# A change to a kernel

A Trainium2 kernel in Tile. Each change is traced through the code before it is run; then its result is given, and at the end why.

## The inputs

From the reference program:

~~~python
D_MODEL = 1024
BATCH = 1
SEQ = 512
DEPTH = 2
POOL_GROUPS = 4
POOL_GROUP_DIM = D_MODEL // 16
POOL_WIDTH = POOL_GROUPS * POOL_GROUP_DIM
POOL_WINDOWS = (2, 4, 8, 16)
MLA_HEADS = 8
MLA_NOPE_DIM = D_MODEL // 16
MLA_ROPE_DIM = D_MODEL // 32
MLA_V_DIM = D_MODEL // 16
MLA_Q_RANK = 3 * D_MODEL // 8
MLA_KV_RANK = D_MODEL // 4
MLA_QK_DIM = MLA_NOPE_DIM + MLA_ROPE_DIM
MLA_WIDTH = MLA_HEADS * MLA_V_DIM
ROPE_THETA = 10000.0
Q_BLOCK = 128
LRU_WIDTH = D_MODEL // 4
LRU_HEADS = 4
LRU_HEAD_DIM = LRU_WIDTH // LRU_HEADS
CONV_WIDTH = 4
LRU_C = 8.0
N_BRANCH = 3
D_FF = 4 * D_MODEL
EPS = 1e-6
IN_POOL_END = POOL_WIDTH
IN_Q_END = IN_POOL_END + MLA_Q_RANK
IN_KV_END = IN_Q_END + MLA_KV_RANK + MLA_ROPE_DIM
IN_LRU_END = IN_KV_END + LRU_WIDTH
IN_COLS = IN_LRU_END + N_BRANCH * D_MODEL
kernel_name = "hybrid_pool_mla_rglru_gated"
~~~

The reference program's inputs, by name, type and shape:

~~~text
x: float32 [1, 512, 1024]
g_mix: float32 [2, 1024]
w_in: float32 [2, 1024, 4256]
w_pool_grp: float32 [2, 4, 64, 64]
pool_scale: float32 [2, 256]
w_pool_proj: float32 [2, 256, 1024]
g_q: float32 [2, 384]
w_q_up: float32 [2, 384, 768]
g_kv: float32 [2, 256]
w_kv_up: float32 [2, 256, 1024]
w_mla_o: float32 [2, 512, 1024]
conv_w: float32 [2, 4, 256]
conv_b: float32 [2, 256]
w_lru_a: float32 [2, 4, 64, 64]
b_lru_a: float32 [2, 256]
w_lru_x: float32 [2, 4, 64, 64]
b_lru_x: float32 [2, 256]
lru_lambda: float32 [2, 256]
w_lru_proj: float32 [2, 256, 1024]
b_gate: float32 [2, 3072]
w_out: float32 [2, 1024, 1024]
g_ffn: float32 [2, 1024]
w_ff1: float32 [2, 1024, 4096]
w_ff2: float32 [2, 4096, 1024]
g_final: float32 [1024]
~~~

## The kernel

This version passes the check below.

~~~python
from contextlib import ExitStack
import numpy as np
import concourse.bass as bass
import concourse.tile as tile
from concourse import mybir
from concourse._compat import with_exitstack
F32 = mybir.dt.float32
F32R = mybir.dt.float32r
AF = mybir.ActivationFunctionType
ALU = mybir.AluOpType
PSUM = bass.MemoryType.PSUM
P = 128
D = 1024
S = 512
L = 2
KB = D // P
NH = 8
NOPE = 64
ROPE = 32
DV = 64
QR = 384
KVR = 256
LRU = 256
POOL = 256
FF = 4096
EPS = 1e-6
ROPE_THETA = 10000.0
QK_SCALE = float((NOPE + ROPE) ** -0.5)
NEG = -1.0e30
HALVES = 2
FB = FF // P // HALVES
C_CKV, C_KR, C_QL, C_LRU, C_POOL = 0, 2, 3, 6, 8
C_K, C_V, C_SMALL, C_Q, C_MIX = 10, 11, 12, 13, 17
C_OUT = C_MIX + 4 * KB
C_FF = C_OUT + KB
FF_STEP = FB + 2 * KB
NCH = C_FF + HALVES * FF_STEP
V_GMIX, V_GQ, V_GKV, V_PSC, V_CW, V_CB = 0, 8, 11, 13, 15, 23
V_BA, V_BX, V_BG, V_LAM, V_GFF = 25, 27, 29, 53, 55
NV = 63
NVEC = L * NV + KB
K_CSE, K_CSO, K_MASK, K_ID, K_ONE, K_ROT, K_CNT, K_INV = 0, 512, 1024, 1536, 1664, 1792, 1920, 1952
NCONST = 1954
@with_exitstack
def trunk(ctx: ExitStack, tc, x_in, wts, vecs, consts, out):
    nc = tc.nc
    pool = lambda name, bufs=1, **kw: ctx.enter_context(tc.tile_pool(name=name, bufs=bufs, **kw))
    const = pool("const")
    xpool = pool("xpool")
    xsp = pool("xsp")
    wpool = pool("wpool")
    tmpp = pool("tmpp")
    ps = pool("ps", space=PSUM)
    def f(ap):
        return ap.bitcast(F32)
    cst = const.tile([P, NCONST], F32, name="cst")
    vec = const.tile([P, NVEC], F32, name="vec")
    x = xpool.tile([P, KB, S], F32, name="x")
    cse, cso = cst[:, K_CSE:K_CSE + S], cst[:, K_CSO:K_CSO + S]
    mask = cst[:, K_MASK:K_MASK + S]
    ident = cst[:, K_ID:K_ID + P]
    ones = const.tile([P, P], F32R, name="ones")
    rot = const.tile([P, P], F32R, name="rot")
    epst = const.tile([P, 1], F32, name="epst")
    hb = const.tile([P, L, 28], F32, name="hb")
    sp4 = const.tile([P, L, 2], F32, name="sp4")
    nsp4 = const.tile([P, L, 2], F32, name="nsp4")
    def vcol(l, c, n=1):
        return vec[:, l * NV + c:l * NV + c + n]
    def acc(name, tag="acc", bufs=3):
        return ps.tile([P, S], F32, tag=tag, bufs=bufs, name=name)
    def tmp(name, dt=F32):
        return tmpp.tile([P, S], dt, tag="tmp", bufs=6, name=name)
    def matmuls(dst, terms):
        n = len(terms)
        for i, (a, b) in enumerate(terms):
            nc.tensor.matmul(dst, lhsT=a, rhs=b, start=(i == 0), stop=(i == n - 1))
    def three(ah, al, bh, bl):
        return [(ah, bh), (ah, bl), (al, bh)]
    loaded = {}
    def load(l, c, cols=1024, off=0):
        raw = wpool.tile([P, 1024], F32, tag="raw", bufs=3, name=f"raw{l}_{c}")
        nc.sync.dma_start(raw[:, :cols], wts[l, c, :, off:off + cols])
        return raw
    def chunk(l, c, cols=1024, off=0):
        raw = loaded.pop((l, c), None)
        if raw is None:
            raw = load(l, c, cols, off)
        hi = wpool.tile([P, 1024], F32R, tag="whi", bufs=2, name=f"whi{l}_{c}")
        lo = wpool.tile([P, 1024], F32R, tag="wlo", bufs=2, name=f"wlo{l}_{c}")
        nc.scalar.copy(hi[:, :cols], raw[:, :cols])
        nc.vector.tensor_tensor(lo[:, :cols], raw[:, :cols], f(hi[:, :cols]), op=ALU.subtract)
        return hi, lo
    def blk(t, k):
        return t[:, k * P:(k + 1) * P]
    def dense(dst, w, acts, off=0):
        terms = []
        for k, (h, lo_) in enumerate(acts):
            terms += three(blk(w[0], off + k), blk(w[1], off + k), h, lo_)
        matmuls(dst, terms)
    def split(src, hi, lo, scale=None):
        if scale is None:
            nc.scalar.copy(hi, src)
            nc.vector.tensor_tensor(lo, src, f(hi), op=ALU.subtract)
        else:
            nc.scalar.activation(hi, src, AF.Copy, scale=scale)
            nc.vector.scalar_tensor_tensor(lo, src, scale, f(hi), op0=ALU.mult, op1=ALU.subtract)
    def sumsq(blocks, name):
        s = tmpp.tile([P, S], F32, tag="ssq", bufs=2, name=f"ssq{name}")
        for i, b in enumerate(blocks):
            if i == 0:
                nc.scalar.activation(s, b, AF.Square)
            else:
                q = tmp(f"sq{name}{i}")
                nc.scalar.activation(q, b, AF.Square)
                nc.gpsimd.tensor_tensor(s, s, q, op=ALU.add)
        return s
    def rsqrt_mean(s, n, dst, name):
        h, lo = tmp(f"nh{name}", F32R), tmp(f"nl{name}", F32R)
        split(s, h, lo)
        tot = acc(f"tot{name}", "o", 1)
        matmuls(tot, [(ones, h), (ones, lo)])
        y, t = tmp(f"ny{name}"), tmp(f"nt{name}")
        nc.scalar.activation(y, tot, AF.Abs_reciprocal_sqrt, bias=epst, scale=1.0 / n)
        nc.scalar.activation(t, y, AF.Square)
        nc.vector.scalar_tensor_tensor(t, tot, n * EPS, t, op0=ALU.add, op1=ALU.mult)
        nc.vector.tensor_scalar(t, t, -0.5 / n, 1.5, op0=ALU.mult, op1=ALU.add)
        nc.vector.tensor_tensor(dst, y, t, op=ALU.mult)
    def sumsq_x(name):
        return sumsq([x[:, k, :] for k in range(KB)], name)
    def norm_x(name, r, s):
        rsqrt_mean(s, D, r, name)
    def rstd_tile(name):
        return tmpp.tile([P, S], F32, tag="rstd", bufs=2, name=f"rstd{name}")
    def gained(l, col, name):
        res = []
        for k in range(KB):
            h = xsp.tile([P, S], F32R, tag="xh", bufs=KB, name=f"xh{name}{k}")
            lo = xsp.tile([P, S], F32R, tag="xl", bufs=KB, name=f"xl{name}{k}")
            split(x[:, k, :], h, lo, vcol(l, col + k))
            res.append((h, lo))
        return res
    def setup():
        nc.scalar.dma_start(vec, vecs)
        nc.sync.dma_start(x[:, 0, :], x_in[0])
        loaded[0, 0] = load(0, 0)
        for k in range(1, KB):
            nc.sync.dma_start(x[:, k, :], x_in[k])
        loaded[0, 1] = load(0, 1)
        nc.sync.dma_start(cst, consts)
        nc.vector.memset(epst, EPS)
        nc.vector.memset(f(ones), 1.0)
    def setup_late():
        nc.vector.tensor_copy(rot, cst[:, K_ROT:K_ROT + P])
    def setup_vectors():
        for l in range(L):
            nc.vector.tensor_scalar(hb[:, l, :], vcol(l, V_BA, 28), 0.5, None, op0=ALU.mult)
        lam = const.tile([P, L, 2], F32, name="lam")
        for l in range(L):
            nc.vector.tensor_copy(lam[:, l, :], vcol(l, V_LAM, 2))
        z = const.tile([P, L, 2], F32, name="z")
        r = const.tile([P, L, 2], F32, name="r")
        s2 = const.tile([P, L, 2], F32, name="s2")
        pl = const.tile([P, L, 2], F32, name="pl")
        nc.scalar.activation(z, lam, AF.Abs)
        nc.scalar.activation(z, z, AF.Exp, scale=-1.0)
        nc.vector.tensor_scalar(r, z, 2.0, None, op0=ALU.add)
        nc.vector.reciprocal(r, r)
        nc.vector.tensor_tensor(z, z, r, op=ALU.mult)
        nc.vector.tensor_tensor(s2, z, z, op=ALU.mult)
        nc.vector.tensor_scalar(pl, s2, 1.0 / 15.0, 1.0 / 13.0, op0=ALU.mult, op1=ALU.add)
        for d in (11.0, 9.0, 7.0, 5.0, 3.0, 1.0):
            nc.vector.tensor_tensor(pl, pl, s2, op=ALU.mult)
            nc.vector.tensor_scalar(pl, pl, 1.0 / d, None, op0=ALU.add)
        nc.vector.tensor_tensor(pl, pl, z, op=ALU.mult)
        nc.vector.tensor_scalar(lam, lam, -1.0, 0.0, op0=ALU.mult, op1=ALU.max)
        nc.vector.tensor_scalar(pl, pl, 8.0, None, op0=ALU.mult)
        nc.vector.scalar_tensor_tensor(sp4, lam, 4.0, pl, op0=ALU.mult, op1=ALU.add)
        nc.vector.tensor_scalar(nsp4, sp4, -1.0, None, op0=ALU.mult)
    def mixer(l, mix, rstd, ssq, xs):
        ot = [tuple(mix.tile([P, S], F32R, tag="ot", bufs=8, name=f"ot{l}_{p}{c}") for c in "hl") for p in range(4)]
        ly = [tuple(mix.tile([P, S], F32R, tag="ly", bufs=4, name=f"ly{l}_{b}{c}") for c in "hl") for b in range(2)]
        py = [tuple(mix.tile([P, S], F32R, tag="py", bufs=4, name=f"py{l}_{b}{c}") for c in "hl") for b in range(2)]
        with ExitStack() as st:
            at = st.enter_context(tc.tile_pool(name=f"at{l}", bufs=1))
            def project(c):
                a = acc(f"in{l}_{c}")
                dense(a, chunk(l, c), xs)
                return a
            def scaled(a, dst):
                nc.vector.tensor_tensor(dst, a, rstd, op=ALU.mult)
            def latent_in(a, tag, b):
                z = at.tile([P, S], F32, tag="z", bufs=7, name=f"z{tag}{l}_{b}")
                scaled(a, z)
                return z
            def latent_norm(zs, gcol, width, tag):
                n = len(zs)
                r = tmp(f"r{tag}{l}")
                rsqrt_mean(sumsq(zs, f"{tag}{l}"), width, r, f"{tag}{l}")
                res = []
                for b in range(n):
                    h = at.tile([P, S], F32R, tag=tag, bufs=2 * n, name=f"{tag}h{l}_{b}")
                    lo = at.tile([P, S], F32R, tag=tag, bufs=2 * n, name=f"{tag}l{l}_{b}")
                    nc.vector.tensor_tensor(zs[b], zs[b], r, op=ALU.mult)
                    split(zs[b], h, lo, vcol(l, gcol + b))
                    res.append((h, lo))
                return res
            a0, a1 = project(C_CKV), project(C_CKV + 1)
            norm_x(f"m{l}", rstd, ssq)
            if l == 0:
                setup_late()
                setup_vectors()
            zc = [latent_in(a0, "ckv", 0), latent_in(a1, "ckv", 1)]
            kra = project(C_KR)
            kr = tmp(f"kr{l}")
            scaled(kra, kr)
            zq = [latent_in(project(C_QL), "ql", 0)]
            ckv = latent_norm(zc, V_GKV, KVR, "ckv")
            nc.vector.tensor_tensor(kr, kr, cso, op=ALU.mult)
            krh, krl = tmp(f"krh{l}", F32R), tmp(f"krl{l}", F32R)
            split(kr, krh, krl)
            zq.append(latent_in(project(C_QL + 1), "ql", 1))
            kt = [tuple(at.tile([P, S], F32R, name=f"kt{l}_{e}{c}") for c in "hl") for e in range(2)]
            nope = [slice(0, 64), slice(64, 128)]
            rope = [slice(64, 128), slice(0, 64)]
            kra = acc(f"kra{l}", "o", 1)
            matmuls(kra, [(rot, krh), (rot, krl)])
            for e in range(2):
                r = rope[e]
                split(kra[r], kt[e][0][r], kt[e][1][r])
            zq.append(latent_in(project(C_QL + 2), "ql", 2))
            def lru_tile(name, dt=F32):
                return at.tile([P, S], dt, tag="v", bufs=8, name=name)
            def lru_in(b):
                z = at.tile([P, S + 8], F32, tag="e", bufs=5, name=f"lz{l}_{b}")
                nc.vector.memset(z[:, 0:8], 0.0)
                scaled(project(C_LRU + b), z[:, 8:])
                u = at.tile([P, S], F32, tag="z", bufs=7, name=f"lu{l}_{b}")
                cw = lambda j: vcol(l, V_CW + 2 * j + b)
                nc.vector.tensor_scalar(u, z[:, 8:8 + S], cw(3), vcol(l, V_CB + b), op0=ALU.mult, op1=ALU.add)
                for j in (2, 1, 0):
                    o = 8 - (3 - j)
                    nc.vector.scalar_tensor_tensor(u, z[:, o:o + S], cw(j), u, op0=ALU.mult, op1=ALU.add)
                return u
            def lru(b, u):
                uh, ul = tmp(f"uh{l}_{b}", F32R), tmp(f"ul{l}_{b}", F32R)
                split(u, uh, ul)
                ra, rx = acc(f"ra{l}_{b}", "s", 2), acc(f"rx{l}_{b}", "s", 2)
                dense(ra, small, [(uh, ul)], b)
                dense(rx, small, [(uh, ul)], 2 + b)
                tr, ti = lru_tile(f"tr{l}_{b}"), lru_tile(f"ti{l}_{b}")
                nc.scalar.activation(tr, ra, AF.Tanh, bias=hb[:, l, b:b + 1], scale=0.5)
                nc.scalar.activation(ti, rx, AF.Tanh, bias=hb[:, l, 2 + b:3 + b], scale=0.5)
                av, th = lru_tile(f"av{l}_{b}"), lru_tile(f"th{l}_{b}")
                sc, ns = sp4[:, l, b:b + 1], nsp4[:, l, b:b + 1]
                nc.scalar.activation(av, tr, AF.Exp, bias=ns, scale=ns)
                nc.scalar.activation(th, tr, AF.Tanh, bias=sc, scale=sc)
                nc.vector.tensor_scalar(tr, th, 1.0, None, op0=ALU.add)
                nc.vector.reciprocal(tr, tr)
                nc.vector.tensor_tensor(th, th, tr, op=ALU.mult)
                nc.scalar.activation(th, th, AF.Sqrt, scale=0.5)
                nc.vector.scalar_tensor_tensor(ti, ti, 1.0, u, op0=ALU.add, op1=ALU.mult)
                nc.vector.tensor_tensor(th, th, ti, op=ALU.mult)
                nc.vector.tensor_tensor_scan(u, av, th, 0.0, op0=ALU.mult, op1=ALU.add)
                split(u, *ly[b])
            def pool_in(b):
                z = at.tile([P, S + 8], F32, tag="e", bufs=5, name=f"pz{l}_{b}")
                nc.gpsimd.memset(z[:, 0:8], 0.0)
                scaled(project(C_POOL + b), z[:, 8:])
                wins = (1, 2) if b == 0 else (1, 2, 4, 8)
                cur = z
                for n, w in enumerate(wins):
                    part = slice(64, 128) if n == len(wins) - 1 else slice(0, 128)
                    nxt = at.tile([P, S + 8], F32, tag="e", bufs=5, name=f"win{l}_{b}{n}")
                    if n < len(wins) - 1:
                        nc.gpsimd.memset(nxt[:, 0:8], 0.0)
                    else:
                        nc.gpsimd.tensor_copy(nxt[0:64, 8:], cur[0:64, 8:])
                    nc.gpsimd.tensor_tensor(nxt[part, 8:], cur[part, 8:], cur[part, 8 - w:8 - w + S], op=ALU.add)
                    cur = nxt
                cnt = cst[:, K_CNT + 16 * b:K_CNT + 16 * b + 16]
                nc.gpsimd.tensor_tensor(cur[:, 8:24], cur[:, 8:24], cnt, op=ALU.mult)
                m = tmp(f"pm{l}_{b}")
                nc.vector.scalar_tensor_tensor(m, cur[:, 8:], cst[:, K_INV + b:K_INV + b + 1], z[:, 8:],
                                               op0=ALU.mult, op1=ALU.subtract)
                split(m, *py[b])
            def pool_out(b):
                w = chunk(l, C_SMALL, 128, 512 + b * P)
                a = acc(f"pa{l}_{b}", "o", 1)
                dense(a, w, [py[b]])
                split(a, *py[b], vcol(l, V_PSC + b))
            small = tuple(lru_tile(f"small{l}{c}", F32R) for c in "hl")
            split(load(l, C_SMALL, 512)[:, :512], *small)
            u0 = lru_in(0)
            qlat = latent_norm(zq, V_GQ, QR, "ql")
            u1 = lru_in(1)
            pool_in(0)
            lru(0, u0)
            pool_in(1)
            lru(1, u1)
            wv = chunk(l, C_V)
            v = []
            for t in range(4):
                a = acc(f"va{l}_{t}")
                terms = []
                for k in range(2):
                    h, lo = ckv[k]
                    terms += three(blk(h, t), blk(lo, t), wv[0][:, k * S:(k + 1) * S], wv[1][:, k * S:(k + 1) * S])
                matmuls(a, terms)
                vv = tuple(at.tile([P, S], F32R, tag="v", bufs=8, name=f"v{l}_{t}{c}") for c in "hl")
                split(a, *vv)
                v.append(vv)
            wk = chunk(l, C_K)
            pt = [at.tile([P, 13, P], F32R, name=f"pt{l}{c}") for c in "hl"]
            for c in range(2):
                nc.vector.memset(f(pt[c][:, 11, :]), 0.0)
            for h in range(NH):
                if h in (1, 2):
                    pool_out(h - 1)
                e, pr = h % 2, h // 2
                if e == 0:
                    wq = chunk(l, C_Q + pr, 768)
                    a = acc(f"ka{l}_{pr}")
                    dense(a, wk, ckv, 2 * pr)
                    for o in range(2):
                        r = nope[o]
                        split(a[r], kt[o][0][r], kt[o][1][r])
                a = acc(f"qa{l}_{h}")
                dense(a, wq, qlat, 3 * e)
                q = tmp(f"q{l}_{h}")
                nc.vector.tensor_tensor(q, a, cso if e else cse, op=ALU.mult)
                qh, ql = (at.tile([P, S], F32R, tag="z", bufs=7, name=f"qt{l}_{h}{c}") for c in "hl")
                split(q, qh, ql)
                kh, kl = kt[e]
                stat = at.tile([P, 8], F32, tag="stat", bufs=3, name=f"stat{l}_{h}")
                probs = []
                for i in range(4):
                    n, nn = (i + 1) * P, max((i + 1) * P, 256)
                    sc = ps.tile([P, S], F32, tag="s", bufs=2, name=f"s{l}_{h}{i}")
                    matmuls(sc[:, :nn], three(blk(qh, i), blk(ql, i), kh[:, :nn], kl[:, :nn]))
                    p = at.tile([P, S + 8], F32, tag="e", bufs=5, name=f"p{l}_{h}{i}")
                    nc.vector.tensor_tensor_reduce(
                        out=p[:, :n], in0=sc[:, :n], in1=mask[:, S - n:], op0=ALU.add, op1=ALU.min,
                        scale=-QK_SCALE, scalar=3.0e38, accum_out=stat[:, i:i + 1])
                    nc.scalar.activation(p[:, :n], p[:, :n], AF.Exp, bias=stat[:, i:i + 1], scale=-1.0,
                                         accum_out=stat[:, 4 + i:5 + i])
                    nc.vector.reciprocal(stat[:, 4 + i:5 + i], stat[:, 4 + i:5 + i])
                    nc.vector.tensor_scalar(p[:, :n], p[:, :n], stat[:, 4 + i:5 + i], None, op0=ALU.mult)
                    probs.append(p)
                for i in range(4):
                    n = i + 1
                    tp = ps.tile([P, 4, P], F32, tag="t", bufs=2, name=f"t{l}_{h}{i}")
                    for j in range(n):
                        nc.tensor.transpose(tp[:, j, :], blk(probs[i], j), ident)
                    dst = [pt[c][:, i:i + 3 * i + 1:3, :] for c in range(2)]
                    split(tp[:, :n, :], *dst)
                o = ps.tile([P, S], F32, tag="o", bufs=1, name=f"o{l}_{h}")
                cols = slice(pr * P, (pr + 1) * P)
                for j in range(4):
                    q0 = min(j, 2)
                    rh, rl = (pt[c][:, 3 * j + q0:3 * j + 4, :] for c in range(2))
                    for m, (aa, bb) in enumerate(three(v[j][0][:, cols], v[j][1][:, cols], rh, rl)):
                        nc.tensor.matmul(o[:, q0 * P:], lhsT=aa, rhs=bb, start=(j == 0 and m == 0), stop=(j == 3 and m == 2))
                r = nope[e]
                split(o[r], ot[pr][0][r], ot[pr][1][r])
        return py, ot, ly
    def merge(l, mg, rstd, xs, branches):
        res = []
        for j in range(KB):
            gates = []
            for b in range(3):
                a = acc(f"ga{l}_{j}{b}")
                dense(a, chunk(l, C_MIX + 4 * j + b), xs)
                g = tmp(f"g{l}_{j}{b}")
                nc.vector.tensor_tensor(g, a, rstd, op=ALU.mult)
                nc.scalar.activation(g, g, AF.Tanh, bias=hb[:, l, 4 + 8 * b + j:5 + 8 * b + j], scale=0.5)
                gates.append(g)
            w = chunk(l, C_MIX + 4 * j + 3)
            off = 0
            for b, br in enumerate(branches):
                a = acc(f"pj{l}_{j}{b}")
                dense(a, w, br, off)
                off += len(br)
                nc.vector.scalar_tensor_tensor(gates[b], gates[b], 1.0, a, op0=ALU.add, op1=ALU.mult)
            nc.gpsimd.tensor_tensor(gates[0], gates[0], gates[1], op=ALU.add)
            nc.gpsimd.tensor_tensor(gates[0], gates[0], gates[2], op=ALU.add)
            h = mg.tile([P, S], F32R, tag="mgh", bufs=KB, name=f"mgh{l}_{j}")
            lo = mg.tile([P, S], F32R, tag="mgl", bufs=KB, name=f"mgl{l}_{j}")
            split(gates[0], h, lo, 0.5)
            res.append((h, lo))
        return res
    def add_x(j, a):
        nc.vector.tensor_tensor(x[:, j, :], x[:, j, :], a, op=ALU.add)
    setup()
    for l in range(L):
        xs = gained(l, V_GMIX, f"m{l}")
        rstd, ssq = rstd_tile(f"m{l}"), sumsq_x(f"m{l}")
        with ExitStack() as st:
            mix = st.enter_context(tc.tile_pool(name=f"mix{l}", bufs=1))
            branches = mixer(l, mix, rstd, ssq, xs)
            with ExitStack() as st2:
                mg = st2.enter_context(tc.tile_pool(name=f"mg{l}", bufs=1))
                merged = merge(l, mg, rstd, xs, branches)
                for j in range(KB):
                    a = acc(f"wo{l}_{j}")
                    dense(a, chunk(l, C_OUT + j), merged)
                    add_x(j, a)
        xs = gained(l, V_GFF, f"f{l}")
        rstd, ssq = rstd_tile(f"f{l}"), sumsq_x(f"f{l}")
        with ExitStack() as st:
            ffp = st.enter_context(tc.tile_pool(name=f"ff{l}", bufs=1))
            for hf in range(HALVES):
                base = C_FF + hf * FF_STEP
                act = []
                first = acc(f"f1{l}_{hf}0")
                dense(first, chunk(l, base), xs)
                if hf == 0:
                    norm_x(f"f{l}", rstd, ssq)
                for m in range(FB):
                    a = first
                    if m:
                        a = acc(f"f1{l}_{hf}{m}")
                        dense(a, chunk(l, base + m), xs)
                    t = tmp(f"ft{l}_{hf}{m}")
                    nc.vector.scalar_tensor_tensor(t, a, 0.0, rstd, op0=ALU.max, op1=ALU.mult)
                    h = ffp.tile([P, S], F32R, tag="ah", bufs=FB + 2, name=f"ah{l}_{hf}{m}")
                    lo = ffp.tile([P, S], F32R, tag="al", bufs=FB + 2, name=f"al{l}_{hf}{m}")
                    nc.scalar.activation(h, t, AF.Square)
                    nc.gpsimd.tensor_tensor(t, t, t, op=ALU.mult)
                    nc.vector.tensor_tensor(lo, t, f(h), op=ALU.subtract)
                    act.append((h, lo))
                for j in range(KB):
                    a = acc(f"f2{l}_{hf}{j}")
                    w0 = chunk(l, base + FB + 2 * j)
                    w1 = chunk(l, base + FB + 2 * j + 1)
                    terms = []
                    for k in range(FB):
                        w, kk = (w0, k) if k < 8 else (w1, k - 8)
                        terms += three(blk(w[0], kk), blk(w[1], kk), *act[k])
                    matmuls(a, terms)
                    add_x(j, a)
    rstd = rstd_tile("fin")
    norm_x("fin", rstd, sumsq_x("fin"))
    for k in range(KB):
        y = tmp(f"y{k}")
        nc.vector.scalar_tensor_tensor(y, x[:, k, :], vec[:, L * NV + k:L * NV + k + 1], rstd, op0=ALU.mult, op1=ALU.mult)
        nc.sync.dma_start(out[k], y)
def _blocks(w):
    k, m = w.shape
    return w.reshape(k // P, P, m // P, P).transpose(2, 1, 0, 3).reshape(m // P, P, k)
def _pack_weights(a):
    f = np.float32
    wts = np.zeros((L, NCH, P, 1024), f)
    o_q = POOL
    o_kv = o_q + QR
    o_kr = o_kv + KVR
    o_lru = o_kr + ROPE
    o_g = o_lru + LRU
    half = ROPE // 2
    for l in range(L):
        w = a["w_in"][l]
        kr = w[:, o_kr:o_lru]
        ks = np.concatenate([kr[:, half:], kr[:, :half]], 1)
        wi = np.concatenate([w[:, o_kv:o_kr], kr, ks, kr, ks, w[:, o_q:o_kv], w[:, o_lru:o_g], w[:, :o_q]], 1)
        wts[l, :10] = _blocks(wi)
        kv = a["w_kv_up"][l].reshape(KVR, NH, NOPE + DV)
        wts[l, C_K] = _blocks(kv[:, :, :NOPE].reshape(KVR, NH * NOPE)).transpose(1, 0, 2).reshape(P, 1024)
        wts[l, C_V] = kv[:, :, NOPE:].reshape(2, P, NH * DV).transpose(1, 0, 2).reshape(P, 1024)
        sm = wts[l, C_SMALL]
        for n, name in enumerate(("w_lru_a", "w_lru_x", "w_pool_grp")):
            for g in range(4):
                c = (2 * n + g // 2) * P + (g % 2) * 64
                sm[(g % 2) * 64:(g % 2) * 64 + 64, c:c + 64] = a[name][l, g]
        wq = a["w_q_up"][l].reshape(QR, NH, NOPE + ROPE)
        for h in range(NH):
            n_, r_ = wq[:, h, :NOPE], wq[:, h, NOPE:]
            s_ = np.concatenate([r_[:, half:], r_[:, :half]], 1)
            b = _blocks(np.concatenate([r_, s_, n_] if h % 2 else [n_, r_, s_], 1))
            wts[l, C_Q + h // 2, :, (h % 2) * QR:(h % 2 + 1) * QR] = b[0]
        gb = _blocks(w[:, o_g:])
        pp, mo, lp = (_blocks(a[n][l]) for n in ("w_pool_proj", "w_mla_o", "w_lru_proj"))
        for j in range(KB):
            for b in range(3):
                wts[l, C_MIX + 4 * j + b] = gb[8 * b + j]
            wts[l, C_MIX + 4 * j + 3] = np.concatenate([pp[j], mo[j], lp[j]], 1)
        wts[l, C_OUT:C_OUT + KB] = _blocks(a["w_out"][l])
        f1 = _blocks(a["w_ff1"][l])
        f2 = _blocks(a["w_ff2"][l])
        for hf in range(HALVES):
            base = C_FF + hf * FF_STEP
            wts[l, base:base + FB] = f1[hf * FB:(hf + 1) * FB]
            part = f2[:, :, hf * FB * P:(hf + 1) * FB * P]
            for j in range(KB):
                wts[l, base + FB + 2 * j] = part[j, :, :1024]
                wts[l, base + FB + 2 * j + 1] = part[j, :, 1024:]
    return wts
def _pack_vectors(a):
    vec = np.zeros((P, NVEC), np.float32)
    def put(c, v):
        n = v.size // P
        vec[:, c:c + n] = v.reshape(n, P).T
    for l in range(L):
        o = l * NV
        for c, name in ((V_GMIX, "g_mix"), (V_GQ, "g_q"), (V_GKV, "g_kv"), (V_PSC, "pool_scale"), (V_CW, "conv_w"),
                        (V_CB, "conv_b"), (V_BA, "b_lru_a"), (V_BX, "b_lru_x"), (V_BG, "b_gate"),
                        (V_LAM, "lru_lambda"), (V_GFF, "g_ffn")):
            put(o + c, a[name][l])
    put(L * NV, a["g_final"])
    return vec
def _constants():
    f = np.float32
    c = np.zeros((P, NCONST), f)
    inv = np.power(f(ROPE_THETA), -np.arange(0, ROPE, 2, dtype=f) / f(ROPE)).astype(f)
    ang = (np.arange(S, dtype=f)[:, None] * inv[None, :]).astype(f).astype(np.float64)
    cos, sin = np.cos(ang).T, np.sin(ang).T
    cs = np.concatenate([cos, cos, -sin, sin], 0)
    c[:, K_CSE:K_CSE + S] = np.concatenate([np.ones((64, S)), cs], 0)
    c[:, K_CSO:K_CSO + S] = np.concatenate([cs, np.ones((64, S))], 0)
    q, k = np.arange(P)[:, None], np.arange(P)[None, :]
    c[:, K_MASK + S - P:K_MASK + S] = np.where(k <= q, 0.0, NEG)
    c[:, K_ID:K_ID + P] = np.eye(P)
    c[:, K_ONE:K_ONE + P] = 1.0
    c[:, K_ROT:K_ROT + P] = (q < 64) & (q % 32 == k % 32)
    win = np.repeat(np.array([[2, 4], [8, 16]]), 64, axis=1)
    for b in range(2):
        w = win[b][:, None]
        t = np.arange(16)[None, :]
        c[:, K_CNT + 16 * b:K_CNT + 16 * b + 16] = w / np.minimum(t + 1, w)
        c[:, K_INV + b] = 1.0 / win[b]
    return c
def kernel(**inputs):
    import concourse.bacc as bacc
    from concourse.bass_utils import run_bass_kernel_spmd
    a = {k: np.asarray(v) for k, v in inputs.items()}
    arrays = {
        "x_in": np.ascontiguousarray(a["x"][0].T).reshape(KB, P, S),
        "wts": _pack_weights(a),
        "vecs": _pack_vectors(a),
        "consts": _constants(),
    }
    nc = bacc.Bacc("TRN2", target_bir_lowering=False, num_devices=1, dynamic_dma_scratch_size=1024)
    args = [nc.dram_tensor(n, v.shape, F32, kind="ExternalInput").ap() for n, v in arrays.items()]
    args.append(nc.dram_tensor("out", (KB, P, S), F32, kind="ExternalOutput").ap())
    with tile.TileContext(nc) as tc:
        trunk(tc, *args)
    r = run_bass_kernel_spmd(nc, [arrays], core_ids=[0])
    o = r.results[0]["out"]
    return np.ascontiguousarray(o.reshape(D, S).T)[None]
~~~

## The check

Each version is built for the chip and then run in the instruction-level simulator with its race detector on. The run must end, and the outputs must be finite and agree with the reference within bounds. A version can fail by a data race, a semaphore race, a deadlock, NaN or inf, wrong values, a read of memory that it has not written, or a refusal by the build. The simulator fills memory that was never written with NaN and refuses most reads of bytes that still belong to an earlier tile. Tile gives a tile its slot at its first write; tiles of one tag take their slots in the order in which the code first writes them, while other ready work may be reordered; a deadlock over slots is found when the kernel is built.

## Change 1, to the kernel above

~~~diff
--- before.py
+++ after.py
@@ -229,8 +229,6 @@
                 r = rope[e]
                 split(kra[r], kt[e][0][r], kt[e][1][r])
             zq.append(latent_in(project(C_QL + 2), "ql", 2))
-            def lru_tile(name, dt=F32):
-                return at.tile([P, S], dt, tag="v", bufs=8, name=name)
             def lru_in(b):
                 z = at.tile([P, S + 8], F32, tag="e", bufs=5, name=f"lz{l}_{b}")
                 nc.vector.memset(z[:, 0:8], 0.0)
@@ -241,17 +239,16 @@
                 for j in (2, 1, 0):
                     o = 8 - (3 - j)
                     nc.vector.scalar_tensor_tensor(u, z[:, o:o + S], cw(j), u, op0=ALU.mult, op1=ALU.add)
+                split(u, *ly[b])
                 return u
             def lru(b, u):
-                uh, ul = tmp(f"uh{l}_{b}", F32R), tmp(f"ul{l}_{b}", F32R)
-                split(u, uh, ul)
-                ra, rx = acc(f"ra{l}_{b}", "s", 2), acc(f"rx{l}_{b}", "s", 2)
-                dense(ra, small, [(uh, ul)], b)
-                dense(rx, small, [(uh, ul)], 2 + b)
-                tr, ti = lru_tile(f"tr{l}_{b}"), lru_tile(f"ti{l}_{b}")
-                nc.scalar.activation(tr, ra, AF.Tanh, bias=hb[:, l, b:b + 1], scale=0.5)
-                nc.scalar.activation(ti, rx, AF.Tanh, bias=hb[:, l, 2 + b:3 + b], scale=0.5)
-                av, th = lru_tile(f"av{l}_{b}"), lru_tile(f"th{l}_{b}")
+                w = chunk(l, C_SMALL, 256, 256 * b)
+                tr, ti = tmp(f"tr{l}_{b}"), tmp(f"ti{l}_{b}")
+                for g, t in enumerate((tr, ti)):
+                    a = acc(f"ra{l}_{b}{g}", "o", 1)
+                    dense(a, w, [ly[b]], g)
+                    nc.scalar.activation(t, a, AF.Tanh, bias=hb[:, l, 2 * g + b:2 * g + b + 1], scale=0.5)
+                av, th = tmp(f"av{l}_{b}"), tmp(f"th{l}_{b}")
                 sc, ns = sp4[:, l, b:b + 1], nsp4[:, l, b:b + 1]
                 nc.scalar.activation(av, tr, AF.Exp, bias=ns, scale=ns)
                 nc.scalar.activation(th, tr, AF.Tanh, bias=sc, scale=sc)
@@ -289,15 +286,11 @@
                 a = acc(f"pa{l}_{b}", "o", 1)
                 dense(a, w, [py[b]])
                 split(a, *py[b], vcol(l, V_PSC + b))
-            small = tuple(lru_tile(f"small{l}{c}", F32R) for c in "hl")
-            split(load(l, C_SMALL, 512)[:, :512], *small)
             u0 = lru_in(0)
             qlat = latent_norm(zq, V_GQ, QR, "ql")
             u1 = lru_in(1)
             pool_in(0)
-            lru(0, u0)
             pool_in(1)
-            lru(1, u1)
             wv = chunk(l, C_V)
             v = []
             for t in range(4):
@@ -317,6 +310,8 @@
             for h in range(NH):
                 if h in (1, 2):
                     pool_out(h - 1)
+                if h in (3, 5):
+                    lru((h - 3) // 2, (u0, u1)[(h - 3) // 2])
                 e, pr = h % 2, h // 2
                 if e == 0:
                     wq = chunk(l, C_Q + pr, 768)
@@ -469,8 +464,9 @@
         sm = wts[l, C_SMALL]
         for n, name in enumerate(("w_lru_a", "w_lru_x", "w_pool_grp")):
             for g in range(4):
-                c = (2 * n + g // 2) * P + (g % 2) * 64
-                sm[(g % 2) * 64:(g % 2) * 64 + 64, c:c + 64] = a[name][l, g]
+                i = g // 2 + 4 if n == 2 else 2 * (g // 2) + n
+                r = (g % 2) * 64
+                sm[r:r + 64, i * P + r:i * P + r + 64] = a[name][l, g]
         wq = a["w_q_up"][l].reshape(QR, NH, NOPE + ROPE)
         for h in range(NH):
             n_, r_ = wq[:, h, :NOPE], wq[:, h, NOPE:]
~~~

### Trace

1. The hunks, in order.
   - (a) `lru_tile` goes, so tag "v" (bufs 8) loses its early users.
   - (b) `lru_in` gains `split(u, *ly[b])`, which writes tag "ly".
   - (c) `lru` takes weights from `chunk(l, C_SMALL, 256, 256 * b)` (tags raw, whi, wlo). Its gate sums move from PSUM tag "s" to "o" (bufs 1), and `tr, ti, av, th` move to tag "tmp" (bufs 6).
   - (d) `small` and its load go, and the early `lru(0, u0)` and `lru(1, u1)` calls go.
   - (e) Heads 3 and 5 call `lru`, so `u0` and `u1` stay in tag "z" (bufs 7) longer.
   - (f) `_pack_weights` permutes the 128-column blocks of chunk C_SMALL.

2. Packing against use. For n=0 (w_lru_a), g=0..3 gives i = 0,0,2,2. For n=1 (w_lru_x), i = 1,1,3,3. For n=2, i = 4,4,5,5.
   - Gate block b starts at column 256·b and holds A, then X. `chunk(..., 256, 256 * b)` fetches exactly those two blocks, and `dense(a, w, [ly[b]], g)` takes `blk(w, g)`: g=0 is A, g=1 is X.
   - Rows and columns inside a block still start at r = 0 or 64, so the block-diagonal shape is kept.
   - `pool_out` reads offset 512 + b·128, that is blocks 4 and 5, the old places.
   - Bias index `2 * g + b`: g=0 gives b, g=1 gives 2+b, equal to the removed `hb` columns. Values agree.

3. Is every byte of the chunk that is used also written? `hi[:, :256]` and `lo[:, :256]` are written, and `blk` reads columns 0–127 and 128–255. Key (l, C_SMALL) is never put in `loaded`, which holds (0,0) and (0,1), so a new load is made. Nothing unwritten is touched.

4. Is `ly` safe with two uses? `ly` is created at the top of `mixer`, with four tiles on bufs 4. `lru_in(b)` writes hi and lo of the convolved u, and the two `dense` calls read them. `nc.vector.tensor_tensor_scan(u, av, th, ...)` then changes u, and the last `split(u, *ly[b])` overwrites `ly`. These are accesses to one named tile, so the dependency tracking orders the overwrite behind the matmul reads. The overwrite also depends on data: scan needs `av`, hence `tr`, and needs `th` times `ti`, hence both gate sums. `merge` reads `ly` after both calls in code order, so it sees the scan output. The split pair equals the old `uh, ul`, so precision is unchanged.

5. Does u still hold the convolution at head 3 or 5? `ti = (ti+1)*u` reads it before the scan writes it, and no other line writes `u0` or `u1`. The slot stays owned until the final `split`.

6. Can tag "z" deadlock? First writes come in this order: zckv0, zckv1, zql0, zql1, zql2, u0, u1, then the qt pairs of heads 0 to 7.
   - If slots were handed out strictly in rotation, qt pair 2's low tile (the 13th) would want u0's slot. u0 is freed only after `lru(0)`, whose "o" tile is first written after head 2's `o`. That would be a cycle.
   - Is allotment by rotation? The unchanged weight path tells: whi has bufs 2, `wk` lives from before head 0 to `ka` at head 6, `wq` 0 takes the other slot, and `pool_out(0)` takes a third tile at head 1. Rotation would make that third tile wait for `wk`, while the acc tiles on the way to ka at head 6 need later `wq` tiles queued behind it in whi. The printed version builds, so any free slot is taken.
   - With free slots, the five latent tiles are released after their norms and u0, u1 hold two, leaving five. Heads 0 and 1 take four, head 2 takes one and then one freed by head 0's scores. Head 3 takes slots from heads 1 and 2. After `lru(0)` six are usable, after `lru(1)` seven. No head needs more than two at once. The cycle does not form.

7. Tags raw, whi and wlo at head 3. `wk` and `wq` 1 hold both whi slots, and `lru(0)` wants a third tile while the last user of `wq` 1 (`qa` of head 3) is written later in the code. Is there a cycle? `qa3` needs qlat, `wq` 1 and an "acc" slot. Tag acc is untouched by `lru`, since its sums use "o", and its predecessors ka1 and qa2 are drained by kt splits and `q2`. So the qa3 matmuls are ready work and may run first, which frees the slot. Its reader `q3` does wait behind th in tag tmp, but the weight release needs only the matmuls. One of three acc slots stays held meanwhile. Then the gate weights load, both `dense` calls finish, and `wq` 2 follows at head 4. Head 5 repeats this with `wq` 2 and qa5. No cycle.

8. Tag "o", one bank. Order around head 3 is o of head 2, ra 0, ra 1, o of head 3. Head 2's o drains through `split(o[r], ...)`. ra 0 drains through the tanh into `tr`, ra 1 into `ti`. Neither depends on head 3 beyond qa3. Around head 5 it is the same. The PSUM bank count stays 3+1+2+2 = 8.

9. Tag tmp, six slots. Order is q2, tr, ti, av, th, q3. q2 is freed once its split is done, which needs only qt slots. Four tiles of `lru` are live at most, leaving room for q3. `tr`, `ti`, `av`, `th` each have full [P, S] writes before reads.

10. Operands. Tanh reads PSUM on ScalarE and writes fp32 SBUF. The reciprocal, scan and multiplies are on VectorE in SBUF, starting at partition 0. The matmul operands are F32R on both sides. The Trainium skill (PSUM page) lets ScalarE read PSUM at any dtype aligned to its element. GpSimd gains nothing. Each gate sum is 512 fp32, one bank, opened by `start` on its first of three terms, so stale written-bits in "o" are cleared.

11. Names and space. `lru_tile` and `small` have no remaining reader. Tag "v" now holds only the eight `v` tiles. The at pool does not grow.

12. Weighing. The riskiest new access is the long hold on u0 and u1 in tag "z", closed by allotment from free slots with five left for qt pairs. Next is the whi slot at heads 3 and 5, closed by qa3 and qa5 being able to run ahead. No fault was found; the forecast is that the version passes.

Verdict before the run: it passes the check (chance of passing: 88 in 100).

### Result

The version passed the check.

## Why change 1 passed

A near version deadlocked:

~~~text
DeadlockException: Deadlock detected!
Tile whi0_12_1070 (needed by I-1072, InstTensorCopy from kernel.py::91) is waiting for a slot of tag 'whi' of pool 'wpool' (bufs=2); all of that tag's slots are held by whi0_10_732, whi0_14_963.
Tile raw0_16_1417 (needed by I-1418, InstDMACopy from kernel.py::83) is waiting for a slot of tag 'raw' of pool 'wpool' (bufs=3); all of that tag's slots are held by raw0_12_1068, raw0_12_1296, raw0_15_1189.
If the tiles on a line above must be live at the same time, raise bufs= for their tag or give some of them another tag.
  line 540, in kernel: with tile.TileContext(nc) as tc:
~~~

From that version to this one:

~~~diff
--- before.py
+++ after.py
@@ -246,5 +246,5 @@
                 tr, ti = tmp(f"tr{l}_{b}"), tmp(f"ti{l}_{b}")
                 for g, t in enumerate((tr, ti)):
-                    a = acc(f"ra{l}_{b}{g}")
+                    a = acc(f"ra{l}_{b}{g}", "o", 1)
                     dense(a, w, [ly[b]], g)
                     nc.scalar.activation(t, a, AF.Tanh, bias=hb[:, l, 2 * g + b:2 * g + b + 1], scale=0.5)
~~~

The place that could most easily have broken is tag `whi` (bufs 2) at heads 3 and 5. At head 3, `wk` and `wq` for pair 1 hold both slots, and `lru(0)` asks `chunk` for a third tile. The pair-1 tile is released only after the `qa` matmuls of head 3, which the code writes after `lru(0)`.

Those matmuls can run ahead only if their own tile is not queued behind the gate sums. `a = acc(f"ra{l}_{b}{g}", "o", 1)` ensures this: tag "acc" then goes from head 2's `qa` straight to head 3's. The gate sums queue in "o", behind head 2's output, which does not need the missing weights.

The near version had `acc(f"ra{l}_{b}{g}")`, so the sums were first written in "acc" ahead of head 3's `qa`. They needed `whi0_12_1070`, which waited on `whi0_10_732` (`wk`) and `whi0_14_963` (pair 1); the latter waited for that `qa`. The message names this hold; the "acc" edge is read from the code. The `raw` line is backlog: `raw0_12_1068` awaits its conversion.

The deciding rule, first writes of one tag in code order with other ready work free to move, comes from the check's text. Tile found the deadlock while building, so nothing reached a chip.

The trace in hindsight. Step 7 decided it: "Tag acc is untouched by `lru`, since its sums use "o"", so the qa3 matmuls may run first and free the slot. The near version's deadlock is the same circle with that condition removed. Recounted, one detail of step 6 does not follow from its own tally: head 2 takes the fifth free slot and only one of the two that head 0 gives back, so head 3 needs head 0's other slot and one of head 1's, and none "from heads 1 and 2" together. Its conclusion about "z" is unaffected. Step 6 inferred from the passing build that any free slot is taken; the message agrees, since `whi0_10_732` and `whi0_14_963` hold both slots although three later chunks (pair 0 and two `pool_out`) were taken between them. The pass settles the doubts about "z", "tmp" and "o" for this build. Step 12 ranked "z" above `whi`; the near run shows `whi` was the closer risk.

To carry over. When a block that loads a weight tile moves between another weight's load and its last use, check that the last use's output tile does not share a tag with the moved block's outputs; otherwise first-write order can stop the use that frees the weight slot.
